# A change to a kernel

A Trainium2 kernel in raw Bass. Each change is traced through the code before it is run; then its result is given, and at the end why.

## The inputs

From the reference program:

~~~python
D_MODEL = 1024
BATCH = 1
SEQ = 512
DEPTH = 1
MIX_WIDTH = D_MODEL
MOBA_WIDTH = MIX_WIDTH // 2
MOBA_HEAD_DIM = 64
MOBA_HEADS = MOBA_WIDTH // MOBA_HEAD_DIM
MOBA_BLOCK = 256
MOBA_TOPK = 3
QUERY_CHUNK = 128
GDN_WIDTH = MIX_WIDTH - MOBA_WIDTH
GDN_HEAD_DIM = 128
GDN_HEADS = GDN_WIDTH // GDN_HEAD_DIM
GDN_CONV = 4
GDN_CHUNK = 64
IN_SPLITS = (MOBA_WIDTH,) * 4 + (GDN_WIDTH,) * 4 + (GDN_HEADS, GDN_HEADS)
IN_WIDTH = sum(IN_SPLITS)
RMS_EPS = 1e-6
NEG_INF = -1e30
A_HEADS = 4
A_DK = 128
A_DV = 128
A_CHUNK = 64
A_QK_W = A_HEADS * A_DK
A_V_W = A_HEADS * A_DV
B_HEADS = 8
B_KV_GROUPS = 2
B_HPG = B_HEADS // B_KV_GROUPS
B_HEAD_DIM = 64
B_Q_W = B_HEADS * B_HEAD_DIM
B_KV_W = B_KV_GROUPS * B_HEAD_DIM
CMP_LEN = 32
CMP_STRIDE = 16
CMP_HIDDEN = 256
SEL_LEN = 64
SEL_TOPK = 16
WINDOW = 512
Q_BLOCK = 128
FORCE_SCORE = 1e4
NEG = -1e30
ROPE_THETA = 500000.0
ROT_DIM = B_HEAD_DIM // 4
D_FF = 4 * D_MODEL
EPS = 1e-6
N_IN = int(sum(IN_SIZES))
def setup_inputs(seed=0):
    out = dict(first_inputs(seed))
    for name, value in second_inputs(seed + 1).items():
        if name != "x":
            out[name + "_2"] = value
    return out
def setup_inputs(seed=0):
    import zlib
    import numpy as np
    out = dict(_drawn_inputs(seed))
    spreads = {}
    factors = {'norm1_g_2': 5.4,
     'lb_param_2': 2.814,
     'hgrn_norm_g_2': 8.0,
     'cmp_pe_k_2': 8.0,
     'cmp_pe_v_2': 38.128,
     'cmp_w1_k_2': 2.87,
     'cmp_w2_k_2': 2.875,
     'norm2_g_2': 14.184,
     'final_g_2': 7.791}
    for name, (base, spread) in spreads.items():
        noise = np.random.default_rng([zlib.crc32(name.encode()), seed]).standard_normal(out[name].shape)
        drawn = base * np.exp(spread * noise) if base else spread * noise
        out[name] = __import__('jax').numpy.asarray(drawn.astype(out[name].dtype))
    for name, factor in factors.items():
        out[name] = (out[name] * factor).astype(out[name].dtype)
    return out
~~~

## The kernel

This version passes the check below. Parts that the changes do not touch are left out, as marked.

~~~python
from contextlib import ExitStack
import numpy as np
import concourse.bass as bass
from concourse import mybir
F32 = mybir.dt.float32
F32R = mybir.dt.float32r
I32 = mybir.dt.int32
ALU = mybir.AluOpType
ACT = mybir.ActivationFunctionType
AX = mybir.AxisListType.X
P = 128
T = 512
NT = T // P
D = 1024
KD = D // P
# ... lines 16 to 19 left out
HG, DG = 4, 128
# ... lines 21 to 25 left out
UPS = 4
# ... lines 27 to 36 left out
U_DZ = U_D1 + UPS * D1_SLABS
# ... lines 38 to 42 left out
U_GATE = U_Q2 + UPS * Q2_SLABS
# ... lines 44 to 47 left out
SLAB_DZ = SLAB_D1 + D1_SLABS
# ... lines 49 to 53 left out
SLAB_GATE = SLAB_Q2 + Q2_SLABS
# ... lines 55 to 68 left out
CONST_COLS, N_CONST = _columns(
    [("ident", P), ("tri", P), ("ones", P), ("future", P), ("rope_swap", P)]
    + [(f"level{s}", P) for s in LEVELS]
    + [("alibi", T), ("causal", T), ("restart", T), ("cmp_hide", NT * CMP_C), ("cmp_keep", NT * CMP_C),
       ("inv_freq", 1)])
PARAM_COLS, N_PARAM = _columns(
    [("norm_pre", KD), ("norm1", KD), ("norm2", KD), ("conv", 48), ("gdn_norm", 1), ("hgrn_norm", 1),
     ("lb", 8), ("a_log", HG), ("dt_bias", HG)])
def constant_table():
# ... lines 78 to 82 left out
    put("ident", row == col)
    put("tri", row <= col)
# ... lines 85 to 95 left out
    put("alibi", np.where(dist >= 0, 0.5 * dist, BIG))
# ... lines 97 to 113 left out
def two_blocks(nc, units, consts, params, x, w_ba, norm_post, final_g, positions, pe_kv, w1_kv, w2_kv, out):
# ... lines 115 to 117 left out
    def sb(name, shape, dtype, at):
        return nc.alloc_sbuf_tensor_at(name, shape, dtype, offset=base + int(at * KB))
    with ctx:
        def sem(name):
            return ctx.enter_context(nc.semaphore(name))
# ... lines 123 to 128 left out
        X = sb("residual", [P, NT, D], F32, 48)
        ht_hi = sb("ht_hi", [P, KD, T], F32R, 64)
        ht_lo = sb("ht_lo", [P, KD, T], F32R, 80)
        def const(name):
            a, b = CONST_COLS[name]
            return C[:, a:b]
        def param(name, k=0, n=1):
            a = PARAM_COLS[name][0] + k
            return PAR[:, a:a + n]
        ident = const("ident")
        PB = sb("feature_major", [P, 20, T], F32, 96)
        PA = sb("token_major", [P, 3, NT, NC], F32, 136)
        V1, Z1, DZ = PA[:, 0], PA[:, 1], PA[:, 2]
        xn = sb("normalized", [P, NT, D], F32, 160)
        wba = sb("w_ba_sb", [P, KD, 8], F32, 176)
        wba_hi = sb("w_ba_hi", [P, KD, P], F32R, 177)
        wba_lo = sb("w_ba_lo", [P, KD, P], F32R, 181)
        ba_row = sb("ba_row", [P, T], F32, 185)
        conv4 = sb("conv_sum", [P, 4, T], F32, 188)
        KM = sb("gdn_k_tok", [P, HG, NT, DG], F32, 160)
        VM = sb("gdn_v_tok", [P, HG, NT, DG], F32, 168)
        GO = sb("gdn_out", [P, NT, HG, DG], F32, 112)
# ... lines 151 to 168 stand in the diff
        hi_split = sem("hi_split")
        w_split = sem("w_split")
        unit_used = sem("unit_used")
        acc_ready = [sem(f"acc_ready{b}") for b in range(3)]
        acc_out = [sem(f"acc_out{b}") for b in range(4)]
        dve = sem("dve_step")
        flipped = sem("flipped")
        flip_hi = sem("flip_hi")
        flip_lo = sem("flip_lo")
        stored = sem("stored")
        class Steps:
            def __init__(self, eng, semaphore):
                self.eng, self.sem, self.at, self.made = eng, semaphore, 0, 0
            def __call__(self, instruction):
                self.at = self.at + 1
                self.made += 1
                instruction.then_inc(self.sem, 1)
                self.eng.wait_ge(self.sem, self.at)
            def loop(self, count, per, first=0):
                start = self.at
                with self.eng.Fori(first, first + count) as i:
# ... lines 190 to 193 left out
                self.at = start + count * per
# ... lines 195 to 201 left out
        def weight_piece(pe, unit, j, b, k0, hi, lo, slab, first, last, tokens_out):
# ... lines 203 to 207 left out
            for kk in range(2):
                k = k0 + kk
                cols = slice(b * P, (b + 1) * P)
                if tokens_out:
                    w = (w_hi[:, slot, kk], w_lo[:, slot, kk])
                    a = (hi[:, k, cols], lo[:, k, cols])
                    done = split_product(pe, acc[b][:], a, w, first and kk == 0, last and kk == 1)
                else:
                    w = (w_hi[:, slot, kk, cols], w_lo[:, slot, kk, cols])
                    a = (hi[:, k], lo[:, k])
                    done = split_product(pe, acc[b][:], w, a, first and kk == 0, last and kk == 1)
            if b == 3:
                done.then_inc(unit_used, 1)
            elif last:
# ... lines 222 to 230 left out
        def slab_in_pieces(pe, unit, hi, lo, slab, tokens_out, units=UPS):
            at = [0]
            def fill(n):
                for p in range(at[0], min(at[0] + n, 4 * units)):
                    j, b = divmod(p, 4)
                    weight_piece(pe, unit + j, j, b, 2 * j, hi, lo, slab, j == 0, j == units - 1, tokens_out)
                at[0] += n
            return fill
# ... lines 239 to 243 left out
        def flip_on_tensor(pe, source, chunks, count, tiles_ready):
            for k in range(chunks):
                n = count + k
# ... lines 247 to 249 left out
                for t in range(NT):
                    if k == 0 and tiles_ready is not None:
                        pe.wait_ge(tiles_ready, t + 1)
                    done = nc.tensor.transpose(aux[k % 4][:, t * P:(t + 1) * P], source(t, k), ident)
                done.then_inc(flipped, 1)
        def flip_hi_part(act, hi, chunks, count, weight):
            for k in range(chunks):
                act.wait_ge(flipped, count + k + 1)
                nc.scalar.activation(hi[:, k], aux[k % 4][:], ACT.Copy, scale=weight(k)).then_inc(flip_hi, 1)
        def flip_lo_part(eng, hi, lo, chunks, count, weight):
            for k in range(chunks):
                eng.wait_ge(flip_hi, count + k + 1)
                nc.vector.scalar_tensor_tensor(out=lo[:, k], in0=aux[k % 4][:], scalar=weight(k),
                                               in1=hi[:, k].bitcast(F32), op0=ALU.mult,
                                               op1=ALU.subtract).then_inc(flip_lo, 1)
        FLIP1, FLIP_MIXED = 0, KD
        FLIP2 = FLIP_MIXED + KD
        FLIP_A, FLIP_B = FLIP2 + KD, FLIP2 + KD + 4
# ... lines 268 to 279 left out
        ss, rstd, tmp4 = small(0, 4), small(4, 4), small(8, 4)
        beta, gcol, ba, rkq, ssq = small(16, 16), small(32, 16), small(48, 32), small(80, 32), small(112, 32)
        eg, egl, dl, c_bk = small(144, 16), small(160, 16), small(176, 16), small(192, 16)
        c_kbg, c_kdec, c_rq, rk_c = small(208, 16), small(224, 16), small(240, 16), small(256, 16)
        half_ss = small(340, 8)
        go_ss, go_rs, t32, nega = small(272, 16), small(288, 16), small(304, 32), small(336, 4)
        nmin, psum_, rs8 = small(0, 16), small(48, 16), small(80, 16)
        q_staged = sem("q_staged")
        scored = sem("scored")
        biased = sem("biased")
        probs = sem("probs_ready")
        probs_flipped = sem("probs_flipped")
        probs_out = sem("probs_out")
        weighed = sem("weighed")
        values_used = sem("values_used")
# ... lines 295 to 302 left out
        def attention_on_tensor(pe, first, B, keys, values, filler, bodies=(0, 2)):
            with pe.Fori(*bodies) as i:
                fill = filler(i)
                def scores(n):
# ... lines 307 to 309 left out
                    if n % 8 == 0:
                        pe.wait_ge(q_staged, i * 2 + (first // 8 + pair + 1))
# ... lines 312 to 316 left out
                def flip(n):
# ... lines 318 to 321 left out
                    for j in range(t + 1):
                        done = nc.tensor.transpose(B.flips[n % len(B.flips)][:, j * P:(j + 1) * P],
                                                   B.pr[:, n % B.ring, j * P:(j + 1) * P], ident)
                    done.then_inc(probs_flipped, 1)
                def weigh(n):
# ... lines 327 to 329 left out
                    pe.wait_ge(values_used, i * BODY + (first + n - back + 1))
# ... lines 331 to 337 left out
                for n in range(BODY):
                    scores(n + B.ring - 1)
                    fill(1)
# ... lines 341 to 361 left out
        def attention_on_vector(eng, first, B, step, queries, bias, gate, result, after_pair, extra):
            for i in step.loop(2, (16 if gate is None else 32) + 2 * extra):
                for pair in range(2):
                    nc.vector.tensor_scalar(B.q_st[:, pair], queries(i, pair), -DH ** -0.5, None,
                                            ALU.mult).then_inc(q_staged, 1)
# ... lines 367 to 377 left out
                def finish(n):
# ... lines 379 to 386 left out
                    nc.vector.scalar_tensor_tensor(out=result(i, pair, h, t),
                                                   in0=B.values[n % len(B.values)][:, :DH],
                                                   scalar=rs8[:, n:n + 1], in1=result(i, pair, h, t),
                                                   op0=ALU.mult, op1=op).then_inc(values_used, 1)
# ... lines 391 to 397 left out
        post_in = sem("post_in")
        names = ("x_squares normalized ba_split ba_product ba_row_out ba_flipped ba_tanh ba_in ba_exps "
                 "sp_log conv_done conv_silu k_padded g_flip g_copy g_square g_reduced gate_sums "
                 "gate_cols gate_exps gate_done tg_ready row_sums qk_ready e_ready dec_in dec_ready u0 "
                 "t0 t0_out masked merged x_ready x_out tx_ready solved wt_ready wn_out vn_ready vn_out "
                 "o_ready o_out o_square z_silu mixed_squares post_done go_done ").split()
        on = {n: sem(n) for n in names}
        def as_heads(bank):
            return bank[:].rearrange("p (h t) -> p h t", h=HG)
        def tile_of(buf, first, n):
            return buf[:, first:first + HG, bass.ts(n, P)]
        def heads(column):
            return column.rearrange("p (t h) -> p t h", h=HG)
        def spread(column, n):
            return column.unsqueeze(2).to_broadcast([P, HG, n])
        def each_head(table):
            return table.unsqueeze(1).to_broadcast([P, HG, table.shape[1]])
        moba_banks = Banks([aux[0], aux[1], acc[0], acc[1]], [aux[2], acc[2]], [aux[3], acc[3]], q_st1, pr1, pt1)
# ... lines 416 to 419 left out
        OA = sb("hgrn_out", [P, NT, HG, DG], F32, 152)
        hn = ("F", "LF", "KK", "B", "E", "EI", "ET", "QD", "KD", "KL", "QL", "KTM", "AM", "SS", "SQ")
        HB = {n: sb(f"hgrn_{n}", [P, T], F32, 160 + 2 * i) for i, n in enumerate(hn)}
        HB["KT"] = HB["F"]
# ... lines 424 to 448 left out
        mt_hi, mt_lo = sb("mt_hi", [P, KD, T], F32R, 128), sb("mt_lo", [P, KD, T], F32R, 144)
# ... lines 450 to 452 left out
        fin_w = sb("final_sb", [P, D], F32, 192)
        c1, c2, dec, h_ss, h_rs = small(16, 4), small(20, 4), small(24, 4), small(32, 16), small(48, 16)
        mn16, sm16 = small(64, 16), small(80, 16)
        names2 = ("x2_squares normalized2 lb_in lb_tanh gate_th h_th h_f h_lf h_b h_exps h_tail h_et "
                 "h_kl h_ktflip h_ktm h_attn h_kv h_states h_o h_oa h_summed rot_ready rot_used roped "
# ... lines 458 to 460 left out
        for n in names2:
            on[n] = sem(n)
        pos_in, fin_in, pe_in, w2_in = sem("pos_in"), sem("fin_in"), sem("pe_in"), sem("w2_in")
        w1_in = [sem(f"w1_in{j}") for j in range(2)]
        w1_used = sem("w1_used")
        CHUNKS = HG_CHUNK
# ... lines 467 to 472 left out
        def hgrn_head_on_tensor(pe, h, fill, with_rotary):
            fill(8)
            if with_rotary:
                pe.wait_ge(on["rot_used"], h * 3 - 5)
# ... lines 477 to 482 left out
                nc.tensor.matmul(aux[1][0:CHUNKS, a:m], HB["KD"][:, a:m], HB["QD"][:, a:m], start=True, stop=True)
                nc.tensor.matmul(aux[1][0:CHUNKS, m:z], HB["KT"][:, a:m], HB["QD"][:, m:z], start=True, stop=True)
                done = nc.tensor.matmul(aux[1][CHUNKS:P, m:z], HB["KD"][:, m:z], HB["QD"][:, m:z],
                                        start=True, stop=True)
# ... lines 487 to 507 left out
        def pe_second(pe):
# ... lines 509 to 514 left out
            for by_token in (False, True):
                with pe.Fori(2 * by_token, 2 * by_token + 2) as h:
                    fill = slab_in_pieces(pe, h * UPS + U_Q2, ht_hi, ht_lo, h + SLAB_Q2, by_token)
                    hgrn_head_on_tensor(pe, h, fill, by_token)
            fill = slab_in_pieces(pe, U_GATE, ht_hi, ht_lo, SLAB_GATE, False)
            fill(1)
            pe.wait_ge(on["rot_used"], N_ROPED)
            rotate(pe, aux[0], FIRST_ROPED + N_ROPED - 1)
            fill(7)
            for kv in range(2):
                pe.wait_ge(on["cmp_blocks"], kv + 1)
                if kv:
                    pe.wait_ge(on["rot_used"], N_ROPED + 1)
# ... lines 528 to 590 left out
            pe.wait_ge(values_used, WINDOW + STEPS + 1)
# ... lines 592 to 607 left out
        def hgrn_head_on_scalar(act, h):
            act.wait_ge(on["h_summed"], h + 1)
# ... lines 610 to 622 left out
            nc.scalar.activation(HB["SQ"][:], aux[3][:], ACT.Square).then_inc(on["h_oa"], 1)
        def act_second(act):
            for t in range(NT):
                act.wait_ge(on["post_done"], t + 1)
                nc.scalar.activation(xn[:, t], X[:, t], ACT.Square,
                                     accum_out=ss[:, t:t + 1]).then_inc(on["x2_squares"], 1)
# ... lines 629 to 700 left out
            flip_hi_part(act, ya_hi, 4, FLIP_A, lambda k: param("hgrn_norm"))
# ... lines 702 to 711 left out
            for t in range(NT):
                act.wait_ge(acc_out[t], SLAB_FF)
                nc.scalar.activation(xn[:, t], X[:, t], ACT.Square,
                                     accum_out=ss[:, t:t + 1]).then_inc(on["x3_squares"], 1)
            flip_hi_part(act, ht_hi, KD, FLIP3, lambda k: param("norm2", k))
            with act.Fori(0, FF_HALVES) as f:
                with act.Fori(0, FF1_SLABS) as i:
                    for b in range(4):
                        act.wait_ge(on["fflo_s"], f * 16 + i * 4 + 1)
# ... lines 721 to 726 left out
            for t in range(NT):
                act.wait_ge(acc_out[t], SLAB_FF + FF_HALVES * SLABS_HALF)
                nc.scalar.activation(xn[:, t], X[:, t], ACT.Square,
                                     accum_out=ss[:, t:t + 1]).then_inc(on["x4_squares"], 1)
        TWO_PI_PARTS = (6.28125, 2029.0 / 2 ** 20, 2 * np.pi - 6.28125 - 2029.0 / 2 ** 20)
        ROUND = 1.5 * 2 ** 23
        def dve_second(eng, step):
            V = nc.vector
            def normalize(squares, target):
                eng.wait_ge(squares, NT)
                step(V.tensor_scalar(ss, ss, 1.0 / D, EPS, ALU.mult, ALU.add))
                rsqrt(step, ss, rstd, tmp4)
                for t in range(NT):
                    V.tensor_scalar(xn[:, t], X[:, t], rstd[:, t:t + 1], None, ALU.mult).then_inc(target, 1)
            def rotary_tables():
# ... lines 742 to 744 left out
                step(V.tensor_scalar(ang, turns, const("inv_freq"), None, ALU.mult))
# ... lines 746 to 761 left out
            flip_lo_part(eng, ht_hi, ht_lo, KD, FLIP2, lambda k: param("norm1", k))
            rotary_tables()
            V.tensor_tensor(c1, param("lb", 0, 4), param("lb", 4, 4), ALU.subtract).then_inc(on["lb_in"], 1)
# ... lines 765 to 771 left out
            def rotary(bank, ch, n):
                turned = rope_t[:, n[1]]
                eng.wait_ge(on["rot_ready"], n[0] + 1)
                V.tensor_tensor(turned, bank[:], rope[:, 1], ALU.mult).then_inc(on["rot_used"], 1)
                step(V.tensor_tensor(PB2[:, ch], PB2[:, ch], rope[:, 0], ALU.mult))
                eng.wait_ge(on["rot_used"], n[0] + 2)
                V.tensor_tensor(PB2[:, ch], PB2[:, ch], turned, ALU.add).then_inc(on["roped"], 1)
                eng.wait_ge(on["roped"], n[0] + 1)
            def hgrn_head_on_vector(h, with_rotary):
                one = bass.ds(h, 1)
# ... lines 782 to 786 left out
                V.tensor_tensor_scan(HB["B"][:], const("restart"), HB["LF"][:], 0.0, ALU.mult,
# ... lines 788 to 795 left out
                step(V.tensor_tensor(HB["KD"][:], HB["KK"][:], HB["EI"][:], ALU.mult))
                eng.wait_ge(on["h_et"], h + 1)
                step(V.tensor_tensor(HB["KT"][:], HB["KK"][:], HB["ET"][:], ALU.mult))
                e4, kt4, kl4 = chunked(HB["E"]), chunked(HB["KT"]), chunked(HB["KL"])
                qd4, ql4 = chunked(HB["QD"]), chunked(HB["QL"])
                last = slice(CHUNKS - 1, CHUNKS)
                shape = [P, NT, CHUNKS]
                step(V.tensor_tensor(ql4[:, :, 1], qd4[:, :, 1], e4[:, :, 0, last].to_broadcast(shape), ALU.mult))
                step(V.tensor_copy(ql4[:, :, 0], qd4[:, :, 0]))
                step(V.tensor_tensor(dec.unsqueeze(2), e4[:, :, 0, last], e4[:, :, 1, last], ALU.mult))
                step(V.tensor_copy(kl4[:, :, 1], kt4[:, :, 1]))
                V.tensor_tensor(kl4[:, :, 0], kt4[:, :, 0], e4[:, :, 1, last].to_broadcast(shape),
# ... lines 808 to 812 left out
                mask = const("tri").bitcast(I32)
# ... lines 814 to 827 left out
                V.tensor_reduce(heads(h_ss)[:, :, one], HB["SQ"][:].rearrange("p (t d) -> p t d", t=NT),
                                AX, ALU.add).then_inc(on["h_summed"], 1)
# ... lines 830 to 854 left out
            eng.wait_ge(on["h_summed"], HG + 1)
            step(V.tensor_scalar(h_ss, h_ss, 1.0 / DG, EPS, ALU.mult, ALU.add))
            rsqrt(step, h_ss, h_rs, t32[:, 0:16])
# ... lines 858 to 876 left out
            for t in range(NT):
                step(V.tensor_tensor(OA[:, t], OA[:, t], spread(h_rs[:, t * HG:(t + 1) * HG], DG), ALU.mult))
                step(V.tensor_tensor(AG[:, t], AG[:, t], OA[:, t].rearrange("p h d -> p (h d)"), ALU.mult))
            def tables_of(name, a):
                table = const(name)[:, 2 * a * CMP_C:2 * (a + 1) * CMP_C].rearrange("p (t c) -> p t c", t=2)
# ... lines 882 to 886 left out
            for a in range(2):
# ... lines 888 to 893 left out
                step(V.tensor_reduce(per_row(mn16), lc[:, half], AX, ALU.min))
                V.tensor_tensor(lc[:, half], each_column(mn16), lc[:, half], ALU.subtract)\
                    .then_inc(on["c_shift"], 1)
            for a in range(2):
# ... lines 898 to 900 left out
                step(V.tensor_reduce(per_row(sm16), pc[:, half], AX, ALU.add))
# ... lines 902 to 915 left out
            flip_lo_part(eng, ya_hi, ya_lo, 4, FLIP_A, lambda k: param("hgrn_norm"))
            eng.wait_ge(on["c_out"], NT)
            for first, branch in ((SELECTED, 1), (WINDOW, 2)):
                eng.wait_ge(values_used, first + 1)
                attention_on_vector(
                    eng, first, branch_banks, step, lambda i, pair: PB2[:, i * 2 + (8 + pair)],
                    lambda h: const("causal"),
                    lambda i, pair, h, t: sg[:, t, bass.ds(i * 6 + (3 * pair + 12 * h + branch), 1)],
                    lambda i, pair, h, t: YB[:, t, bass.ds(i * 2 * DH + (pair * DH + 4 * DH * h), DH)],
# ... lines 925 to 932 left out
            flip_lo_part(eng, yb_hi, yb_lo, 4, FLIP_B, lambda k: 1.0)
            branch_a_out(1)
            with eng.Fori(0, 2) as s:
                for b in range(4):
# ... lines 937 to 943 left out
                    V.scalar_tensor_tensor(out=mt_lo[:, s * 4 + b], in0=both, scalar=0.5,
                                           in1=mt_hi[:, s * 4 + b].bitcast(F32), op0=ALU.mult,
                                           op1=ALU.subtract).then_inc(on["mt_lo_s"], 1)
            def add_to_residual(slab, last_unit, n):
                for b in range(4):
                    wait_bank(eng, b, slab, last_unit)
                    cols = X[:, b, bass.ts(n, NC)]
# ... lines 951 to 954 left out
            flip_lo_part(eng, ht_hi, ht_lo, KD, FLIP3, lambda k: param("norm2", k))
            with eng.Fori(0, FF_HALVES) as f:
                with eng.Fori(0, FF1_SLABS) as i:
# ... lines 958 to 960 left out
                    for b in range(4):
                        eng.wait_ge(on["ffhi_s"], f * 16 + i * 4 + (b + 1))
                        V.tensor_tensor(ff_lo[:, i * 4 + b], ff_s[:, b], ff_hi[:, i * 4 + b].bitcast(F32),
                                        ALU.subtract).then_inc(on["fflo_s"], 1)
# ... lines 965 to 969 left out
            step(V.tensor_scalar(ss, ss, 1.0 / D, EPS, ALU.mult, ALU.add))
            rsqrt(step, ss, rstd, tmp4)
            for t in range(NT):
                V.scalar_tensor_tensor(out=xn[:, t], in0=X[:, t], scalar=rstd[:, t:t + 1], in1=fin_w[:],
                                       op0=ALU.mult, op1=ALU.mult).then_inc(on["final_s"], 1)
        def sp_rest(sp):
            rows = out.rearrange("(t p) d -> p t d", p=P)
            for t in range(NT):
                sp.wait_ge(on["final_s"], t + 1)
                sp.dma_start(rows[:, t], xn[:, t]).then_inc(stored, 16)
            sp.wait_ge(stored, 16 * NT)
# ... lines 981 to 987 stand in the diff
                sp.dma_start(raw[:, j].rearrange("p k n -> p (k n)"), units[j]).then_inc(raw_in[j], 16)
            sp.dma_start(wba[:].rearrange("p k n -> p (k n)"), w_ba).then_inc(small_in, 16)
            with sp.Fori(1, N_UNITS // RING) as i:
                for j in range(RING):
                    sp.wait_ge(w_split, i * RING + (j - RING + 1))
                    sp.dma_start(raw[:, j].rearrange("p k n -> p (k n)"),
                                 units[i * RING + j]).then_inc(raw_in[j], 16)
            sp_rest(sp)
        @block.gpsimd
        def _(pool):
            one = const("ones")[:, 0:1].unsqueeze(2).to_broadcast([P, 2, NC])
# ... lines 999 to 1008 left out
            pool.wait_ge(consts_in, 32)
# ... lines 1010 to 1013 left out
                    split(i * RING + j, i, j, True)
        def delta_tile_on_tensor(pe, n, fill):
            def per_head(bank, left, right, start=True, stop=True):
                for h in range(HG):
                    done = nc.tensor.matmul(bank[:, h * P:(h + 1) * P], left(h), right(h), start=start, stop=stop)
                return done
# ... lines 1020 to 1029 stand in the diff
            done.then_inc(on["t0"], 1)
            fill(1)
            pe.wait_ge(on["t0_out"], n + 1)
            for m in range(6):
                mask = G[f"MA{(m + 1) % 2}"]
                pe.wait_ge(on["masked"], n * 6 + m + 1)
                if m:
                    pe.wait_ge(on["merged"], n * 10 + 2 * m - 1)
                per_head(aux[1], lambda h: mask[:, h], lambda h: G["TI"][:, h]).then_inc(on["x_ready"], 1)
                fill(1)
# ... lines 1040 to 1042 left out
                if m < 5:
                    per_head(aux[2], lambda h: G["U"][:, h], lambda h: G["XS"][:, h]).then_inc(on["tx_ready"], 1)
                per_head(aux[3], lambda h: G["XS"][:, h], lambda h: G["U"][:, h]).then_inc(on["tx_ready"], 1)
            pe.wait_ge(on["solved"], n + 1)
            per_head(aux[0], lambda h: G["KBG"][:, h], lambda h: G["U"][:, h]).then_inc(on["wt_ready"], 1)
            fill(2)
            pe.wait_ge(on["wn_out"], n + 1)
            for h in range(HG):
                nc.tensor.matmul(aux[1][:, h * P:(h + 1) * P], G["U"][:, h], G["VB"][:, h],
                                 start=True, stop=False)
                done = nc.tensor.matmul(aux[1][:, h * P:(h + 1) * P], G["WN"][:, h], G["S"][:, h],
                                        start=False, stop=True)
            done.then_inc(on["vn_ready"], 1)
            fill(3)
            pe.wait_ge(on["vn_out"], n + 1)
            for h in range(HG):
                nc.tensor.matmul(aux[2][:, h * P:(h + 1) * P], G["QD"][:, h], G["S"][:, h],
                                 start=True, stop=False)
                nc.tensor.matmul(aux[2][:, h * P:(h + 1) * P], G["INT"][:, h], G["VN"][:, h],
                                 start=False, stop=True)
            per_head(aux[3], lambda h: G["KDEC"][:, h], lambda h: G["VN"][:, h]).then_inc(on["o_ready"], 1)
        @block.tensor
        def _(pe):
            for count in (*acc_ready, scored):
                pe.sem_inc(count, 1)
            pe.wait_ge(consts_in, 32)
            flip_on_tensor(pe, lambda t, k: xn[:, t, k * P:(k + 1) * P], KD, FLIP1, on["normalized"])
            with pe.Fori(0, D1_SLABS) as i:
                weight_slab(pe, i * UPS + U_D1, ht_hi, ht_lo, i + SLAB_D1, False, operand=(flip_lo, FLIP1))
            pe.wait_ge(on["ba_split"], 2)
            for k in range(KD):
                done = split_product(pe, aux[2][:], (wba_hi[:, k], wba_lo[:, k]),
                                     (ht_hi[:, k], ht_lo[:, k]), k == 0, k == KD - 1)
            done.then_inc(on["ba_product"], 1)
            fill = slab_in_pieces(pe, U_DZ, ht_hi, ht_lo, SLAB_DZ, True)
            fill(2)
            pe.wait_ge(on["ba_row_out"], 1)
            for t in range(NT):
                done = nc.tensor.transpose(aux[3][:, t * 8:(t + 1) * 8], ba_row[0:8, t * P:(t + 1) * P],
                                           ident[0:8, 0:8])
            done.then_inc(on["ba_flipped"], 1)
            for n in range(12):
                fill(1)
                pe.wait_ge(on["conv_silu"], n + 2)
                if n >= 2:
                    pe.wait_ge(on["g_copy"], n - 1)
                for t in range(NT):
                    done = nc.tensor.transpose(aux[n % 2][:, t * P:(t + 1) * P],
                                               PB[:, n, t * P:(t + 1) * P], ident)
                done.then_inc(on["g_flip"], 1)
            pe.wait_ge(on["gate_sums"], 1)
            nc.tensor.matmul(aux[2][:, 0:16], const("tri"), gcol, start=True, stop=True)
            nc.tensor.matmul(aux[2][:, 16:32], const("ones"), gcol, start=True,
                             stop=True).then_inc(on["gate_cols"], 1)
            fill(2)
            for by_token in (False, True):
                with pe.Fori(2 * by_token, 2 * by_token + 2) as n:
                    fill = slab_in_pieces(pe, n * UPS + U_Q1, ht_hi, ht_lo, n + SLAB_Q1, by_token)
                    delta_tile_on_tensor(pe, n, fill)
            pe.wait_ge(on["k_padded"], 1)
            for b in range(4):
                pe.wait_ge(acc_out[b], SLAB_O1)
            attention_on_tensor(pe, MOBA, moba_banks, lambda i, pair, h: kz[:, i * 2 + pair, h],
                                lambda i, pair, h, j: V1[:, j, bass.ds(i * 2 * P + (pair * P + h * DH), DH)],
                                lambda i: lambda n: None)
            pe.wait_ge(on["go_done"], NT)
            pe.wait_ge(values_used, MOBA + STEPS + 1)
            flip_on_tensor(pe, lambda t, k: PA[:, 1 + k // 4, t, (k % 4) * P:(k % 4 + 1) * P], KD, FLIP_MIXED, None)
            for i in range(O1_SLABS):
                weight_slab(pe, i * UPS + U_O1, ht_hi, ht_lo, i + SLAB_O1, True, operand=(flip_lo, FLIP_MIXED),
                            in_turn=i == O1_SLABS - 1)
            pe_second(pe)
        def delta_tile_on_scalar(act, n):
            act.wait_ge(on["row_sums"], n + 1)
            nc.scalar.activation(G["EG"][:], aux[0][:], ACT.Exp).then_inc(on["e_ready"], 1)
            act.wait_ge(on["dec_in"], n + 1)
            nc.scalar.activation(G["DEC"][:], G["DEC"][:], ACT.Exp).then_inc(on["dec_ready"], 1)
            act.wait_ge(on["t0"], n + 1)
            nc.scalar.activation(G["TI"][:], aux[0][:], ACT.Copy).then_inc(on["t0_out"], 1)
            for m in range(6):
                act.wait_ge(on["x_ready"], n * 6 + m + 1)
                nc.scalar.activation(G["XS"][:], aux[1][:], ACT.Copy).then_inc(on["x_out"], 1)
            act.wait_ge(on["wt_ready"], n + 1)
            nc.scalar.activation(G["WN"][:], aux[0][:], ACT.Copy, scale=-1.0).then_inc(on["wn_out"], 1)
            act.wait_ge(on["vn_ready"], n + 1)
            nc.scalar.activation(G["VN"][:], aux[1][:], ACT.Copy).then_inc(on["vn_out"], 1)
        @block.scalar
# ... lines 1130 to 1137 stand in the diff
            flip_hi_part(act, ht_hi, KD, FLIP1, lambda k: param("norm_pre", k))
            with act.Fori(0, D1_SLABS) as i:
                for b in range(4):
                    wait_bank(act, b, i + SLAB_D1, i * UPS + (U_D1 + UPS - 1))
                    nc.scalar.activation(PB[:, i * 4 + b], acc[b][:], ACT.Copy).then_inc(acc_out[b], 1)
                for b in range(4):
                    act.wait_ge(on["conv_done"], i * 4 + (b + 1))
                    alone(act)
                    nc.scalar.activation(PB[:, i * 4 + b], conv4[:, b], ACT.Silu).then_inc(on["conv_silu"], 1)
# ... lines 1147 to 1150 left out
            nc.scalar.activation(heads(beta), bv[:, :, 0:4], ACT.Tanh, scale=0.5).then_inc(on["ba_tanh"], 1)
            nc.scalar.activation(nega, param("a_log", 0, HG), ACT.Exp).then_inc(on["ba_tanh"], 1)
            nc.scalar.activation(t32[:, 0:16], t32[:, 0:16], ACT.Exp, scale=-1.0).then_inc(on["ba_exps"], 1)
            act.wait_ge(on["ba_exps"], 1)
            nc.scalar.activation(t32[:, 16:32], t32[:, 0:16], ACT.Ln, bias=1.0).then_inc(on["sp_log"], 1)
            for n in range(12):
                act.wait_ge(on["g_flip"], n + 1)
                if n < 8:
                    act.wait_ge(on["g_reduced"], n + 1)
                if n < 4:
                    nc.scalar.activation(sq[:], aux[n % 2][:], ACT.Square).then_inc(on["g_copy"], 1)
                elif n < 8:
                    nc.scalar.activation(sq[:], aux[n % 2][:], ACT.Square).then_inc(on["g_square"], 1)
                    nc.scalar.activation(KM[:, n - 4], aux[n % 2][:], ACT.Copy).then_inc(on["g_copy"], 1)
                else:
                    nc.scalar.activation(VM[:, n - 8], aux[n % 2][:], ACT.Copy).then_inc(on["g_copy"], 1)
# ... lines 1167 to 1171 left out
            nc.scalar.activation(egl, aux[2][:, 16:32], ACT.Exp).then_inc(on["gate_exps"], 1)
            act.wait_ge(on["gate_done"], 1)
            nc.scalar.activation(dl, dl, ACT.Exp).then_inc(on["gate_exps"], 1)
            for by_token in (False, True):
                with act.Fori(2 * by_token, 2 * by_token + 2) as n:
                    delta_tile_on_scalar(act, n)
                    for b in range(4):
# ... lines 1179 to 1190 stand in the diff
            for n in range(O1_SLABS):
                for b in range(4):
                    wait_bank(act, b, n + SLAB_O1, n * UPS + (U_O1 + UPS - 1))
                    nc.scalar.activation(xn[:, b, n * NC:(n + 1) * NC], acc[b][:], ACT.Square,
                                         accum_out=half_ss[:, 4 * n + b:4 * n + b + 1])\
                        .then_inc(on["mixed_squares"], 1)
            act_second(act)
# ... lines 1198 to 1209 stand in the diff
            V.tensor_copy(wba_hi[:, :, 0:8], wba[:]).then_inc(on["ba_split"], 1)
# ... lines 1211 to 1222 stand in the diff
                    eng.wait_ge(acc_out[b], i + (SLAB_D1 + 1))
                    src = PB[:, i * 4 + b]
                    taps = PAR[:, bass.ds(i * 16 + (PARAM_COLS["conv"][0] + 4 * b), 4)]
                    step(V.tensor_scalar(conv4[:, b], src, taps[:, 3:4], None, ALU.mult))
                    for back in (1, 2):
                        step(V.scalar_tensor_tensor(out=conv4[:, b, back:], in0=src[:, :T - back],
                                                    scalar=taps[:, 3 - back:4 - back], in1=conv4[:, b, back:],
# ... lines 1230 to 1236 left out
            step(V.tensor_tensor(bv[:, :, 4:8], bv[:, :, 4:8],
                                 param("dt_bias", 0, HG).unsqueeze(1).to_broadcast([P, NT, HG]), ALU.add))
            V.scalar_tensor_tensor(out=heads(t32[:, 0:16]), in0=bv[:, :, 4:8], scalar=-1.0, in1=bv[:, :, 4:8],
                                   op0=ALU.mult, op1=ALU.max).then_inc(on["ba_in"], 1)
            eng.wait_ge(on["sp_log"], 1)
            eng.wait_ge(on["ba_tanh"], 2)
            step(V.tensor_scalar(beta, beta, 0.5, 0.5, ALU.mult, ALU.add))
            step(V.scalar_tensor_tensor(out=heads(gcol), in0=bv[:, :, 4:8], scalar=0.0,
                                        in1=heads(t32[:, 16:32]), op0=ALU.max, op1=ALU.add))
# ... lines 1246 to 1251 stand in the diff
                V.tensor_reduce(sums[:, n // 4, :, n % 4], sq[:], AX, ALU.add).then_inc(on["g_reduced"], 1)
            eng.wait_ge(on["g_reduced"], 9)
            step(V.tensor_scalar(ssq, ssq, EPS, None, ALU.add))
# ... lines 1255 to 1260 stand in the diff
            step(V.tensor_copy(t32, aux[2][:, 0:32]))
            V.tensor_tensor(dl, t32[:, 16:32], t32[:, 0:16], ALU.subtract).then_inc(on["gate_done"], 1)
# ... lines 1263 to 1279 stand in the diff
                step(V.tensor_tensor(G["DEC"][:], row_decay, spread(gc_col[:, four], P), ALU.subtract))
                V.tensor_tensor(G["DEC"][:], G["DEC"][:], each_head(const("future")),
                                ALU.add).then_inc(on["dec_in"], 1)
# ... lines 1283 to 1289 stand in the diff
                V.tensor_tensor(G["U"][:], each_head(ident), G["MA0"][:], ALU.subtract).then_inc(on["u0"], 1)
# ... lines 1291 to 1296 stand in the diff
                eng.wait_ge(on["t0_out"], n + 1)
                for m in range(5):
                    eng.wait_ge(on["tx_ready"], n * 11 + 2 * m + 1)
                    V.tensor_tensor(G["TI"][:], G["TI"][:], as_heads(aux[2]), ALU.subtract).then_inc(on["merged"], 1)
                    eng.wait_ge(on["tx_ready"], n * 11 + 2 * m + 2)
# ... lines 1302 to 1342 stand in the diff
            eng.wait_ge(post_in, 16)
            for n in range(O1_SLABS):
                cols = slice(n * NC, (n + 1) * NC)
                for b in range(4):
                    eng.wait_ge(on["mixed_squares"], 4 * n + b + 1)
                    V.tensor_tensor(mixed[:, b, cols], acc[b][:], post_w[:, cols], ALU.mult)\
                        .then_inc(acc_out[b], 1)
            step(V.tensor_tensor(ss, half_ss[:, 0:4], half_ss[:, 4:8], ALU.add))
            row_norm(ss, NT, D)
            for t in range(NT):
                eng.wait_ge(acc_out[t], SLAB_B2)
                V.scalar_tensor_tensor(out=X[:, t], in0=mixed[:, t], scalar=rstd[:, t:t + 1], in1=X[:, t],
                                       op0=ALU.mult, op1=ALU.add).then_inc(on["post_done"], 1)
            dve_second(eng, step)
def kernel(**inputs):
# ... lines 1358 to 1361 left out
    q2 = w2[:, 2048:2560].reshape(D, 2, 4, DH).transpose(0, 2, 1, 3).reshape(D, NC)
# ... lines 1363 to 1370 left out
    slabs += at(gate, 0, NC, D, D + NC)
# ... lines 1372 to 1381 left out
    put("norm_pre", by_partition(a["norm_pre_w"][0]))
# ... lines 1383 to 1393 left out
    arrays = {
# ... lines 1395 to 1398 left out
        "w_ba": w[:, 4096:4104].reshape(KD, P, 8).transpose(1, 0, 2).reshape(P, 8 * KD),
        "norm_post": np.broadcast_to(a["norm_post_w"][0], (P, D)),
        "final_g": np.broadcast_to(a["final_g_2"], (P, D)),
# ... lines 1402 to 1410 left out
    result = nc.dram_tensor("result", (T, D), F32, kind="ExternalOutput").ap()
    two_blocks(nc, out=result, **aps)
    r = run_bass_kernel_spmd(nc, [arrays], core_ids=[0])
    return r.results[0]["result"].reshape(1, T, D)
~~~

## The check

Each version is built for the chip and then run in the instruction-level simulator with its race detector on. The run must end, and the outputs must be finite and agree with the reference within bounds. A version can fail by a data race, a semaphore race, a deadlock, NaN or inf, wrong values, a read of memory that it has not written, or a refusal by the build. The simulator fills memory that was never written with NaN and refuses most reads of bytes that still belong to an earlier tile.

## Change 1, to the kernel above

~~~diff
--- before.py
+++ after.py
@@ -151,18 +151,19 @@
         g_names = ("KT", "TG", "IB", "EG", "DEC", "AT", "INT", "QD", "KBG", "KDEC", "VB", "U", "TI", "S")
         G = {n: sb(f"gdn_{n}", [P, HG, DG], F32, 176 + 2 * i) for i, n in enumerate(g_names)}
         sq = sb("gdn_squares", [P, NT, DG], F32, 204)
-        G["MA0"], G["MA1"], G["XS"], G["WN"], G["VN"] = G["TG"], G["IB"], G["EG"], G["DEC"], G["TG"]
+        G["VN"] = sb("gdn_new_values", [P, HG, DG], F32, 204)
+        G["MA0"], G["MA1"], G["XS"], G["WN"] = G["TG"], G["IB"], G["EG"], G["DEC"]
         kz = sb("k_padded", [P, 4, 2, T], F32, 96)
-        q_st1 = sb("q_staged", [P, 2, T], F32, 176)
+        q_st1 = sb("q_staged", [P, 2, T], F32, 192)
         pr1 = sb("probs", [P, 4, T], F32, 180)
         pt1 = sb("probs_t", [P, 2, T], F32, 188)
-        alibi = sb("alibi_bias", [P, 2, T], F32, 192)
+        alibi = [sb("alibi_even", [P, T], F32, 176), sb("alibi_odd", [P, T], F32, 200)]
         mixed = sb("mixed", [P, NT, D], F32, 96)
         post_w = sb("norm_post_sb", [P, D], F32, 196)
         acc = [nc.alloc_psum_tensor(f"acc{b}", [P, NC], F32) for b in range(4)]
         aux = [nc.alloc_psum_tensor(f"aux{b}", [P, NC], F32) for b in range(4)]
         consts_in = sem("consts_in")
-        x_in = sem("x_in")
+        x_in = [sem(f"x_in{t}") for t in range(NT)]
         wait_passed = sem("wait_passed")
         small_in = sem("small_in")
         raw_in = [sem(f"raw_in{j}") for j in range(RING)]
@@ -981,7 +982,8 @@
         block = ctx.enter_context(nc.Block())
         @block.sync
         def _(sp):
-            sp.dma_start(X[:], x.rearrange("(t p) d -> p t d", p=P)).then_inc(x_in, 16)
+            for t in range(NT):
+                sp.dma_start(X[:, t], x[t * P:(t + 1) * P]).then_inc(x_in[t], 16)
             sp.dma_start(C[:], consts).then_inc(consts_in, 16)
             sp.dma_start(PAR[:], params).then_inc(consts_in, 16)
             for j in range(RING):
@@ -1020,10 +1022,12 @@
             pe.wait_ge(on["tg_ready"], n + 1)
             nc.tensor.matmul(aux[0][:], const("ones"), G["TG"][:], start=True, stop=True)
             nc.tensor.matmul(aux[1][:], const("ones"), G["IB"][:], start=True, stop=True).then_inc(on["row_sums"], 1)
+            fill(2)
+            pe.wait_ge(on["o_out"], n + 1)
             per_head(aux[2], lambda h: G["KT"][:, h], lambda h: G["KT"][:, h])
             per_head(aux[3], lambda h: G["KT"][:, h],
                      lambda h: PB[:, h, bass.ts(n, P)]).then_inc(on["qk_ready"], 1)
-            fill(4)
+            fill(2)
             pe.wait_ge(on["u0"], n + 1)
             for h in range(HG):
                 done = nc.tensor.transpose(aux[0][:, h * P:(h + 1) * P], G["U"][:, h], ident)
@@ -1130,8 +1134,8 @@
         def _(act):
             for count in (*acc_out, on["conv_silu"]):
                 act.sem_inc(count, 1)
-            act.wait_ge(x_in, 16)
-            for t in range(NT):
+            for t in range(NT):
+                act.wait_ge(x_in[t], 16)
                 nc.scalar.activation(xn[:, t], X[:, t], ACT.Square,
                                      accum_out=ss[:, t:t + 1]).then_inc(on["x_squares"], 1)
             act.wait_ge(consts_in, 32)
@@ -1179,12 +1183,12 @@
                         wait_bank(act, b, n + SLAB_Q1, n * UPS + (U_Q1 + UPS - 1))
                         target = PA[:, n + -2, b] if by_token else PB[:, n * 4 + (12 + b)]
                         nc.scalar.activation(target, acc[b][:], ACT.Copy).then_inc(acc_out[b], 1)
-                    act.wait_ge(on["o_out"], n + 1)
-                    nc.scalar.activation(G["XS"][:], GO[:, n], ACT.Square).then_inc(on["o_square"], 1)
+                    act.wait_ge(on["o_out"], n + 2)
+                    nc.scalar.activation(G["AT"][:], GO[:, n], ACT.Square).then_inc(on["o_square"], 1)
             for b in range(4):
                 act.wait_ge(acc_out[b], SLAB_O1)
             nc.scalar.activation(Z1, Z1, ACT.Silu).then_inc(on["z_silu"], 1)
-            act.wait_ge(on["o_out"], NT)
+            act.wait_ge(on["o_out"], NT + 1)
             act.dma_start(post_w[:], norm_post).then_inc(post_in, 16)
             attention_on_scalar(act, MOBA, moba_banks, lambda i: None)
             flip_hi_part(act, ht_hi, KD, FLIP_MIXED, lambda k: param("gdn_norm") if k >= 4 else 1.0)
@@ -1198,12 +1202,18 @@
         @block.vector
         def _(eng):
             step = Steps(eng, dve)
-            for count in (values_used, on["g_reduced"], on["rot_used"], on["h_summed"], on["mt_lo_s"], on["fflo_s"]):
+            for count in (values_used, on["g_reduced"], on["o_out"], on["rot_used"], on["h_summed"], on["mt_lo_s"], on["fflo_s"]):
                 eng.sem_inc(count, 1)
             V = nc.vector
             def row_norm(squares, n, width):
                 step(V.tensor_scalar(ss, ss, 1.0 / width, EPS, ALU.mult, ALU.add))
                 rsqrt(step, ss, rstd, tmp4)
+            eng.wait_ge(on["x_squares"], NT)
+            row_norm(ss, NT, D)
+            for t in range(NT):
+                V.tensor_scalar(xn[:, t], X[:, t], rstd[:, t:t + 1], None, ALU.mult).then_inc(on["normalized"], 1)
+            eng.wait_ge(consts_in, 32)
+            flip_lo_part(eng, ht_hi, ht_lo, KD, FLIP1, lambda k: param("norm_pre", k))
             eng.wait_ge(small_in, 16)
             step(V.memset(wba_hi[:].bitcast(F32), 0.0))
             step(V.memset(wba_lo[:].bitcast(F32), 0.0))
@@ -1211,12 +1221,6 @@
             eng.wait_ge(on["ba_split"], 1)
             V.tensor_tensor(wba_lo[:, :, 0:8], wba[:], wba_hi[:, :, 0:8].bitcast(F32),
                             ALU.subtract).then_inc(on["ba_split"], 1)
-            eng.wait_ge(on["x_squares"], NT)
-            row_norm(ss, NT, D)
-            for t in range(NT):
-                V.tensor_scalar(xn[:, t], X[:, t], rstd[:, t:t + 1], None, ALU.mult).then_inc(on["normalized"], 1)
-            eng.wait_ge(consts_in, 32)
-            flip_lo_part(eng, ht_hi, ht_lo, KD, FLIP1, lambda k: param("norm_pre", k))
             for i in step.loop(3, 12):
                 eng.wait_ge(on["conv_silu"], i * 4 + 1)
                 for b in range(4):
@@ -1246,6 +1250,12 @@
             V.scalar_tensor_tensor(out=heads(gcol), in0=heads(gcol), scalar=-1.0,
                                    in1=nega.unsqueeze(1).to_broadcast([P, NT, HG]), op0=ALU.mult,
                                    op1=ALU.mult).then_inc(on["gate_sums"], 1)
+            def prepare_tile(n):
+                four = bass.ts(n, HG)
+                step(V.tensor_tensor(G["TG"][:], each_head(const("tri")), spread(gcol[:, four], P), ALU.mult))
+                step(V.tensor_copy(G["KT"][:], tile_of(PB, 4, n)))
+                V.tensor_tensor(G["IB"][:], each_head(ident), spread(c_bk[:, four], P),
+                                ALU.mult).then_inc(on["tg_ready"], 1)
             sums = ssq.rearrange("p (s t h) -> p s t h", s=2, h=HG)
             for n in range(8):
                 eng.wait_ge(on["g_copy"] if n < 4 else on["g_square"], n + 1 if n < 4 else n - 3)
@@ -1255,6 +1265,9 @@
             rsqrt(step, ssq, rkq, t32)
             rq, rk = rkq[:, 0:16], rkq[:, 16:32]
             step(V.tensor_tensor(c_bk, beta, rk, ALU.mult))
+            gc_col = t32[:, 0:16]
+            eng.wait_ge(on["g_copy"], 12)
+            prepare_tile(0)
             step(V.tensor_scalar(c_rq, rq, DG ** -0.5, None, ALU.mult))
             eng.wait_ge(on["gate_exps"], 2)
             step(V.tensor_tensor(c_kbg, c_bk, eg, ALU.mult))
@@ -1263,17 +1276,8 @@
             eng.wait_ge(on["gate_exps"], 3)
             step(V.tensor_tensor(c_kdec, rk, dl, ALU.mult))
             step(V.memset(G["S"][:], 0.0))
-            gc_col = t32[:, 0:16]
-            eng.wait_ge(on["g_copy"], 12)
-            def delta_tile_on_vector(n, beside):
+            def delta_tile_on_vector(n, beside, after_solved, last):
                 four = bass.ts(n, HG)
-                step(V.tensor_copy(G["KT"][:], tile_of(PB, 4, n)))
-                step(V.tensor_tensor(G["TG"][:], each_head(const("tri")), spread(gcol[:, four], P), ALU.mult))
-                V.tensor_tensor(G["IB"][:], each_head(ident), spread(c_bk[:, four], P),
-                                ALU.mult).then_inc(on["tg_ready"], 1)
-                step(V.tensor_tensor(G["KBG"][:], KM[:, :, n], spread(c_kbg[:, four], DG), ALU.mult))
-                step(V.tensor_tensor(G["KDEC"][:], KM[:, :, n], spread(c_kdec[:, four], DG), ALU.mult))
-                step(V.tensor_tensor(G["VB"][:], VM[:, :, n], spread(beta[:, four], DG), ALU.mult))
                 eng.wait_ge(on["qk_ready"], n + 1)
                 eng.wait_ge(on["e_ready"], n + 1)
                 row_decay = aux[0][:].rearrange("p (h t) -> p h t", h=HG)
@@ -1283,7 +1287,6 @@
                 step(V.tensor_tensor(G["QD"][:], tile_of(PB, 0, n), G["EG"][:], ALU.mult))
                 eng.wait_ge(on["dec_ready"], n + 1)
                 step(V.tensor_tensor(G["DEC"][:], G["DEC"][:], spread(rk[:, four], P), ALU.mult))
-                step(V.tensor_tensor(G["INT"][:], as_heads(aux[3]), G["DEC"][:], ALU.mult))
                 step(V.tensor_tensor(G["AT"][:], as_heads(aux[2]), G["DEC"][:], ALU.mult))
                 step(V.tensor_tensor(G["AT"][:], as_heads(aux[1]), G["AT"][:], ALU.mult))
                 step(V.tensor_tensor(G["MA0"][:], G["AT"][:], each_head(const("level1")), ALU.mult))
@@ -1291,6 +1294,7 @@
                 def mask_level(m):
                     V.tensor_tensor(G[f"MA{(m + 1) % 2}"][:], G["AT"][:], each_head(const(f"level{LEVELS[m + 1]}")),
                                     ALU.mult).then_inc(on["masked"], 1)
+                step(V.tensor_tensor(G["INT"][:], as_heads(aux[3]), G["DEC"][:], ALU.mult))
                 mask_level(0)
                 eng.wait_ge(on["u0"], n + 1)
                 mask_level(1)
@@ -1302,41 +1306,50 @@
                     V.tensor_tensor(G["U"][:], G["U"][:], as_heads(aux[3]), ALU.subtract).then_inc(on["merged"], 1)
                     if m < 4:
                         mask_level(m + 2)
+                    if m == 0:
+                        step(V.tensor_tensor(G["KBG"][:], KM[:, :, n], spread(c_kbg[:, four], DG), ALU.mult))
+                    if m == 1:
+                        step(V.tensor_tensor(G["KDEC"][:], KM[:, :, n], spread(c_kdec[:, four], DG), ALU.mult))
+                    if m == 2:
+                        step(V.tensor_tensor(G["VB"][:], VM[:, :, n], spread(beta[:, four], DG), ALU.mult))
                     beside(m)
                 eng.wait_ge(on["tx_ready"], n * 11 + 11)
                 V.tensor_tensor(G["U"][:], G["U"][:], as_heads(aux[3]), ALU.subtract).then_inc(on["solved"], 1)
+                after_solved(n)
                 eng.wait_ge(on["o_ready"], n + 1)
-                step(V.tensor_tensor(G["S"][:], G["S"][:], spread(egl[:, four], DG), ALU.mult))
-                step(V.tensor_tensor(G["S"][:], G["S"][:], as_heads(aux[3]), ALU.add))
+                if not last:
+                    step(V.tensor_tensor(G["S"][:], G["S"][:], spread(egl[:, four], DG), ALU.mult))
+                    step(V.tensor_tensor(G["S"][:], G["S"][:], as_heads(aux[3]), ALU.add))
                 V.tensor_tensor(GO[:, n], as_heads(aux[2]), spread(c_rq[:, four], DG),
                                 ALU.mult).then_inc(on["o_out"], 1)
                 eng.wait_ge(on["o_square"], n + 1)
-                step(V.tensor_reduce(go_ss[:, four], G["XS"][:], AX, ALU.add))
+                step(V.tensor_reduce(go_ss[:, four], G["AT"][:], AX, ALU.add))
             def pad_keys(m):
                 if m < 4:
                     step(V.memset(kz[:, m], 0.0))
                     for h in range(2):
                         step(V.tensor_copy(kz[h * DH:(h + 1) * DH, m, h], PB[h * DH:(h + 1) * DH, 16 + m]))
             for n in step.loop(NT - 1, 15):
-                delta_tile_on_vector(n, lambda m: None)
+                delta_tile_on_vector(n, lambda m: None, lambda n: prepare_tile(n + 1), False)
             for b in range(4):
                 eng.wait_ge(acc_out[b], SLAB_Q1 + 2)
-            delta_tile_on_vector(NT - 1, pad_keys)
-            step(V.tensor_copy(alibi[:, 0], const("alibi")))
-            V.tensor_scalar(alibi[:, 1], const("alibi"), 0.5, None, ALU.mult).then_inc(on["k_padded"], 1)
+            def make_alibi(n):
+                step(V.tensor_copy(alibi[0][:], const("alibi")))
+                V.tensor_scalar(alibi[1][:], const("alibi"), 0.5, None, ALU.mult).then_inc(on["k_padded"], 1)
+            delta_tile_on_vector(NT - 1, pad_keys, make_alibi, True)
             step(V.tensor_scalar(go_ss, go_ss, 1.0 / DG, EPS, ALU.mult, ALU.add))
             rsqrt(step, go_ss, go_rs, t32[:, 0:16])
             eng.wait_ge(on["k_padded"], 1)
             eng.wait_ge(on["z_silu"], 1)
             def after_pair(i, pair):
                 for h in range(2):
-                    step(V.tensor_scalar(alibi[:, h], alibi[:, h], 0.25, None, ALU.mult))
+                    step(V.tensor_scalar(alibi[h][:], alibi[h][:], 0.25, None, ALU.mult))
                 t = i * 2 + pair
                 step(V.tensor_tensor(GO[:, t], GO[:, t], spread(go_rs[:, bass.ts(t, HG)], DG), ALU.mult))
                 V.tensor_tensor(DZ[:, t], DZ[:, t], GO[:, t].rearrange("p h d -> p (h d)"),
                                 ALU.mult).then_inc(on["go_done"], 1)
             attention_on_vector(eng, MOBA, moba_banks, step, lambda i, pair: PB[:, i * 2 + (12 + pair)],
-                                lambda h: alibi[:, h], None,
+                                lambda h: alibi[h], None,
                                 lambda i, pair, h, t: Z1[:, t, bass.ds(i * 2 * P + (pair * P + h * DH), DH)],
                                 after_pair, 3)
             flip_lo_part(eng, ht_hi, ht_lo, KD, FLIP_MIXED, lambda k: param("gdn_norm") if k >= 4 else 1.0)
~~~

### Trace

1. The hunks in order.
- Layout: VN gets its own tile at 204 KiB. `q_st1` moves to 192, and alibi splits into tiles at 176 and 200. `x_in` becomes four semaphores.
- Sync: four X DMAs, one per t.
- PE delta tile: `fill(4)` becomes `fill(2)`, a wait on `o_out`, two `per_head` on aux[2]/aux[3], then `fill(2)`.
- ACT: a wait per `x_in[t]`, `o_out` thresholds raised by one, and the square goes to AT instead of XS.
- DVE: a seed on `o_out`, normalization moved ahead of the w_ba split, and `prepare_tile`. KBG/KDEC/VB move into the merge loop and INT moves later. There is an `after_solved` hook, no S update on the last tile, and `make_alibi`.

2. Addresses. G starts at 176 in 2 KiB steps: KT 176, TG 178, IB 180, EG 182, DEC 184, AT 186, INT 188, QD 190, KBG 192, KDEC 194, VB 196, U 198, TI 200, S 202. VN at 204 shares bytes with `sq`, also [P,512] fp32. `q_st1` covers KBG and KDEC, alibi covers KT and TI, `pr1` covers IB to AT, `pt1` covers INT and QD, and `post_w` covers VB and U. The layout reaches no higher than before.

3. X loads. ACT waits `x_in[t]` ≥ 16 before reading X[:, t], with one semaphore per DMA, so no increments mix. DVE reads X only after `x_squares` ≥ 4, which follows all four waits.

4. DVE start order. Could the later w_ba split block PE? PE first needs `normalized`, then `flip_lo` for the D1 slabs, then `ba_split` ≥ 2. DVE now produces them in that order. The w_ba buffers at 176-185 do not touch xn (160-176). No cycle.

5. The `o_out` count. DVE seeds 1, so tile n brings it to n+2. PE in tile n waits n+1: 1 at n=0 (seed), 2 at n=1, 4 at n=3, each meaning that the previous tile's output is read. ACT waits n+2, and 5 at the end, which is `NT + 1`. Every increment comes from DVE in order.

6. `step.loop(NT - 1, 15)` requires exactly 15 steps. New body: DEC subtract 1, QD 2, DEC times rk 3, AT 4 and 5, MA0 6, INT 7, KBG 8, KDEC 9, VB 10, TG 11 and KT 12 in `prepare_tile`, S 13 and 14, reduce 15. The count matches. The last tile omits the S steps outside the loop, where `at` advances per call.

7. Pieces of weight work per PE tile: 2 + 2 + 1 + 6 + 2 + 3 = 16, equal to 4 times UPS. No slab piece is lost.

8. Does `prepare_tile(n+1)` overwrite live data? It runs after DVE waits `tx_ready` ≥ 11n+11, the last matmul of m=5. TG is MA0, read by PE at m=5; IB is MA1, last read at m=4; KT was read before `qk_ready`. The Trainium skill's TensorE page says matmuls complete in program order, so all three reads are over. VN formerly lived in TG and would have been written afterwards; at 204 it is clear. The trips prepare 1, 2 and 3; tile 0 is prepared before the loop.

9. PE can now begin tile n+1 before DVE finishes tile n. Its `ones` matmuls write aux[0] and aux[1]. ACT's WN read of aux[0] is closed by `wn_out`, and its VN read of aux[1] by `vn_out`. DVE still reads aux[2] for GO and aux[3] for S; the new `o_out` wait stands before the `per_head` calls on those banks. The S add is stepped before GO, so `o_out` covers both. In tile 3 nobody reads aux[3] for S.

10. EG shares bytes with XS. ACT writes EG in tile n+1 after `row_sums`, when PE's XS reads are complete. The square now goes to AT. DVE's last AT read is `mask_level(5)` at m=3, before `o_out`, and DVE rewrites AT only after `o_square` and the stepped reduce.

11. INT moved after U's creation. It reads aux[3] and DEC. PE next writes aux[3] after `masked`, which `mask_level(0)` raises after the INT step. PE's earlier transpose writes aux[0], another bank. WN overwrites DEC only after `wt_ready`. Order holds.

12. KBG, KDEC and VB are written at m=0, 1, 2, each stepped, before `solved` lets PE read KBG. Their previous readers ended before `o_ready` of tile n-1, which DVE waited. At n=0, KBG and KDEC lie on `conv4`, whose ACT readers preceded the `conv_silu` and flip chain.

13. `prepare_tile(0)` now precedes the `gate_exps` waits. Is gcol settled? Its write raises only `gate_sums`, and DVE does not wait on that. After it come eight reduces, `wait_ge(on["g_reduced"], 9)`, the ssq step, rsqrt and the c_bk step. The skill calls VectorE strict FIFO, and says that one intervening DVE op removes the same-engine stale read; here many stand between, with completed waits. A detector demanding a direct wait would object, but PE's `row_sums` pair, with one increment on the second matmul, already rests on later completion covering earlier work. c_bk is stepped. The bytes at 176-182 held w_ba parts, whose readers ended before `ba_row_out` and the flips; `g_copy` ≥ 12 follows those.

14. Last tile. `make_alibi` writes KT and TI after `tx_ready` 44: KT ended at `qk_ready`, TI's last reader was the m=5 `x_ready` matmul. `k_padded` rises earlier than before, so can PE start attention while aux[0..3] or KBG/KDEC are in use? Scores wait on `q_staged`, which DVE raises only after `o_ready`, `o_out`, `o_square` and the reduce. That also protects `q_st1`, `pr1` and `pt1`. The `post_w` DMA waits `o_out` ≥ 5, after PE's reads of U and VB.

15. kz overlaps PB channels 0-7. `pad_keys(0)` runs at m=0 of tile 3; the K copy was made in tile 2's hook, QD is stepped, and PE's PB read ended at `qk_ready`. Closed.

16. Deadlock check. PE in tile n+1 waits `o_out` n+2, which needs only `o_ready` n+1, already issued by PE. ACT drains acc banks before its own `o_out` wait. PE's extra `fill(2)` needs those drains, which do not depend on PE's later work.

17. The bias lambda now returns `alibi[h]`, a tensor rather than an access pattern. The consuming lines are left out; the printed uses take `[:]`, and slicing yields a pattern.

18. Nothing found fails. The riskiest new access is `prepare_tile(0)` reading gcol, closed by `wait_ge(on["g_reduced"], 9)` and in-order VectorE work. Next is the early tile overlap on aux[2]/aux[3], closed by `pe.wait_ge(on["o_out"], n + 1)`. The forecast is a pass.

Verdict before the run: it passes the check (chance of passing: 86 in 100).

### Result

The version failed with a data race.

~~~text
PsumBankConflict: PSUM bank conflict (core 0): Activation READ(aux2) and the earlier PE WRITE(aux2) both use PSUM bank 6, partitions 0-31, and nothing orders them: the earlier instruction is PE instruction #510 and engine Activation is only synchronized with PE instructions through #494.
Prior Instruction I-702 :  PE Matmult out=[dt.float32@aux2_set+128:[[512, 128], [1, 128]]] in=[dt.float32@gdn_KT_69_set+128:[[512, 128], [1, 128]], dt.float32@gdn_KT_69_set+128:[[512, 128], [1, 128]]] start_tensor_calc=True stop_tensor_calc=True tile_size=(128, 128) tile_position=(0, 0) 
Current Instruction I-4681 : ACT Activation wait:S[gate_cols]>=1 out=[dt.float32@small_51_set+144:[[384, 128], [1, 16]]] in=[dt.float32@aux2_set:[[512, 128], [1, 16]], 0, 1, 0] func=ActivationFunctionType.Exp  update:S[gate_exps]++1
~~~

## Trying a fix

The current instruction is ACT's `Exp`, which waits on `gate_cols` and reads `aux2` columns 0 to 15. The prior one is PE #510, tile 0's `per_head(aux[2], ...)` on KT; Activation is synchronized with PE only through #494. Before the change, `tg_ready` rose after DVE had waited `gate_exps` 2 and 3, so it also protected the gate columns. `prepare_tile(0)` now raises it before those waits, and the seed lets `pe.wait_ge(on["o_out"], n + 1)` pass at n = 0. DVE's `tensor_copy(t32, aux[2][:, 0:32])` is exposed in the same way. The repair must order all these reads before PE's write. `gate_done` does: DVE raises it after `gate_exps` 2 and the stepped copy. Waiting beside `o_out` keeps the early `ones` matmuls on aux[0] and aux[1].

~~~diff
--- before.py
+++ after.py
@@ -1024,4 +1024,5 @@
             nc.tensor.matmul(aux[1][:], const("ones"), G["IB"][:], start=True, stop=True).then_inc(on["row_sums"], 1)
             fill(2)
+            pe.wait_ge(on["gate_done"], 1)
             pe.wait_ge(on["o_out"], n + 1)
             per_head(aux[2], lambda h: G["KT"][:, h], lambda h: G["KT"][:, h])
~~~

PE cannot reach the `aux[2]` product until both ACT exponentials and DVE's copy have ended. No cycle arises: `gate_done` needs `gate_cols` and `g_copy` 12, both served by work PE issued before tile 0. Later tiles find the count already at 1, and no step count or address changes. A later fault hidden by this first stop remains possible, most likely in the tile overlap or the attention start, but the recount finds those accesses ordered. Chance of passing: 85 in 100.

The patched version passed the check.

The run confirms that `pe.wait_ge(on["gate_done"], 1)` before the first write to aux[2] closes the reported conflict and that the check finds no second fault behind it; the patched version was not run on a chip. It cures the fault and keeps every part of the change. PE's first `fill(2)` and its `ones` matmuls may still run early. In tiles 1 to 3 the wait is already met. Moving the `o_out` seed on DVE to after the stepped `t32` copy would also serve.

## Why change 1 failed

The deciding rule is in the message and on the PSUM page of the Trainium skill: two engines on one bank and quadrant must be ordered, whichever columns they touch. Before the change `tg_ready` was raised inside `delta_tile_on_vector`, after DVE's gate waits and the copy, and nothing else held PE back. That page says that a chip does not arbitrate: if the two accesses meet, it reports an error and the colliding read mostly gets wrong data. If PE's product comes first, it has already replaced the gate sums in the columns that ACT and DVE read. So a chip is exposed too (not run).

The trace in hindsight. Step 9 failed. It said "DVE still reads aux[2] for GO and aux[3] for S; the new `o_out` wait stands before the `per_head` calls". That is true from tile 1 on. At n=0 the wait passes on the seed that step 5 had itself counted ("1 at n=0 (seed)"). Step 13 saw that "`prepare_tile(0)` now precedes the `gate_exps` waits" but asked only whether `gcol` was settled and who had used the bytes of the new tiles. It never asked what the early `tg_ready` releases on PE.

The printed line `nc.scalar.activation(egl, aux[2][:, 16:32], ACT.Exp)` and the `t32` copy show two readers of that bank behind the old order. Step 18 then closed the aux[2] overlap with the same wait. The counts of 15 steps and 16 pieces hold. The doubt over `gcol` in step 13 and over `alibi[h]` in step 17 did not stop the patched version, which keeps both.

To carry over. When a signal is raised earlier, list what the released engine reads and writes next, with PSUM counted by bank and quadrant, and check each conflicting access by another engine, on the first trip too. A wait that the seed alone meets orders nothing that comes after the seed.
